# A change to a kernel

A Trainium2 kernel in raw Bass. Each change is traced through the code before it is run; then its result is given, and at the end why.

## The inputs

From the reference program:

~~~python
D_MODEL = 1024
BATCH = 1
SEQ = 512
DEPTH = 1
DEC_BATCH = 8
DEC_SEQ = 8
PAST_LEN = 4096
PAGE_SIZE = 128
N_META = 16
D_LRU = 1024
LRU_BLOCKS = 16
LRU_BW = D_LRU // LRU_BLOCKS
LRU_CONV = 4
LRU_C = 8.0
ML_HEADS = 4
D_ML = 1024
ML_DH = D_ML // ML_HEADS
MLSTM_CHUNK = 64
D_FF = 2816
FFN_CONV = 3
N_IN = D_LRU + 4 * D_ML + 2 * ML_HEADS + 2 * D_MODEL
EPS = 1e-6
kernel_name = "hawk_mlstm_parallel_gated_convffn_step"
~~~

The reference program's inputs, by name, type and shape:

~~~text
x_prompt: float32 [1, 512, 1024]
x_sample: float32 [8, 8, 1024]
state_lru_conv: float32 [1, 8, 3, 1024]
state_lru_h: float32 [1, 8, 1024]
state_mlstm_C: float32 [1, 8, 4, 256, 256]
state_mlstm_n: float32 [1, 8, 4, 256]
state_mlstm_m: float32 [1, 8, 4]
state_ffn_conv: float32 [1, 8, 2, 5632]
meta_tokens: float32 [16, 1024]
norm1_g: float32 [1, 1024]
w_in: float32 [1, 1024, 7176]
b_in: float32 [1, 7176]
lru_conv_w: float32 [1, 4, 1024]
lru_conv_b: float32 [1, 1024]
lru_w_r: float32 [1, 16, 64, 64]
lru_b_r: float32 [1, 1024]
lru_w_i: float32 [1, 16, 64, 64]
lru_b_i: float32 [1, 1024]
lru_lambda: float32 [1, 1024]
mlstm_head_g: float32 [1, 1024]
w_branch_a: float32 [1, 1024, 1024]
w_branch_b: float32 [1, 1024, 1024]
w_out: float32 [1, 1024, 1024]
norm2_g: float32 [1, 1024]
w_up: float32 [1, 1024, 5632]
ffn_conv_w: float32 [1, 3, 5632]
ffn_conv_b: float32 [1, 5632]
w_down: float32 [1, 2816, 1024]
final_g: float32 [1024]
~~~

## The kernel

This version passes the check below. Parts that the changes do not touch are left out, as marked.

~~~python
import numpy as np
import concourse.bass as bass
from concourse import mybir
from contextlib import ExitStack
F32 = mybir.dt.float32
F32R = mybir.dt.float32r
ALU = mybir.AluOpType
ACT = mybir.ActivationFunctionType
AX = mybir.AxisListType
ds = bass.ds
D = 1024
P = 128
KT = D // P
SEQ, META = 512, 16
TP = SEQ + META
NB, LS = 8, 8
T = TP + NB * LS
M0 = META - 2
HALF = M0 + 2 * P
BEGIN = 512 - HALF
HALF_D = T // 2
TD = T - META
TT = -(-T // P)
# ... lines 24 to 27 left out
LW, FW = 4, 3
FF = 2816
UPT = 2 * FF // P
HK = FF // P // 2
# ... lines 32 to 40 left out
COL_GA = COL_F + HEADS
COL_GB = COL_GA + D
C_N1, C_N2, C_BIN, C_BGA, C_BGB, C_CW, C_CB, C_BR, C_BI = 0, 8, 16, 56, 64, 72, 104, 112, 120
C_LAM, C_HG, C_H0 = 128, 136, 144
C_NS, C_FCB, C_FG = 256, 320, 364
# ... lines 46 to 48 left out
NROW = 15
COL_GROUPS = ((0, 8), (8, NROW))
ROWS = [128, 80, 116, 88, 44, 96, 96] + [88] * 8
B_GATE, B_U, B_GA, B_HEAD0, B_WA = 0, 1, 9, 17, 25
# ... lines 53 to 57 left out
B_HALF = 2 * HK + 8
B_END = B_FFN + 2 * B_HALF
# ... lines 60 to 67 stand in the diff
GATE_W = 32 + HEADS
def job(n):
    f, part = n % 8, n // 8
    return (f, 0, SPLIT) if part == 0 else (f, SPLIT, T)
PARTS = (1, 2, 0, 3)
TILES, T_NEXT = {}, T_HEAD0
for h_ in range(-1, HEADS):
    names = [("proj", h_ + 1, n_) for n_ in range(8)]
    for name_ in names:
        TILES[name_] = T_NEXT
        T_NEXT += 1
# ... lines 79 to 88 stand in the diff
UGR = LW - 1 + LS
UW = US + UGR * NB
UN = UW - (LW - 1)
UH = UN // 2
# ... lines 93 to 98 stand in the diff
TW = TT * P
PAIR = 2 * LS
# ... lines 101 to 113 left out
TB = 4 * T
SLOT = 4 * HK * P
WS = P + 16
# ... lines 117 to 122 left out
CV_N = SEQ + UG * NB
# ... lines 124 to 139 left out
        self.eng, self.sem, self.base, self.n = eng, sem, 0, 0
# ... lines 141 to 144 left out
    def wait(self):
        self.eng.wait_ge(self.sem, self.base + self.n)
# ... lines 147 to 166 left out
def hybrid_layer(nc, a, o):
    w_in, b_in = a["w_in"][0], a["b_in"][0]
    ctx = ExitStack()
    with ctx:
        base = 16512
        def sb(name, shape, off, dt=F32):
            return nc.alloc_sbuf_tensor_at(name, shape, dt, offset=base + off)
        def sem(name):
            return ctx.enter_context(nc.semaphore(name))
        o_a = 6 * SLOT
        o_c = o_a + 16 * TB + LINE
        o_b = o_c + 8 * TB
        o_h = o_b + 8 * TB
        o_p = o_h + 85568
        stage = sb("stage", [P, 2, HK * P], 0)
        whi = sb("whi", [P, 2, HK * P], 2 * SLOT, F32R)
        wlo = sb("wlo", [P, 2, HK * P], 4 * SLOT, F32R)
        def shifted(name, off):
            return sb(name, [P, 8 * T + 2], off, F32R)[:, 2:].rearrange("p (k t) -> p k t", t=T)
        def early(x, kk, t1):
            return bass.AP(x.tensor, x.offset + T * kk - 2, [x.ap[0], [1, t1 + 2]])
# ... lines 188 to 190 left out
        xh, xl = x_split[:, 0:8], x_split[:, 8:16]
        merged = sb("merged", [P, 8, T], o_c)
        hb = sb("hb", [P, 8, T], o_b)
        gs = sb("gate_scratch", [HEADS, 6, T], o_b)
        sq_tok = [sb(f"sq_tok{j}", [P, D], o_b + 4 * D * j) for j in range(2)]
# ... lines 196 to 204 stand in the diff
        def head_slot(name, shape, off):
            return [sb(f"{name}{s}", shape, o_h + SB * s + off) for s in range(2)]
# ... lines 207 to 265 left out
        pr = sb("product", [P, TD], o_c + 3 * TB + 8 * D)
        whi3 = sb("whi_third", [P, HK * P], o_p - 2 * SLOT - 64, F32R)
# ... lines 268 to 275 stand in the diff
        def gate_rows_of(ap, j):
            return bass.AP(ap.tensor, ap.offset + 32 * j, [ap.ap[0], [HEADS, 2], [1, HEADS]])
        def spaced(w):
            return w[:, 0:KT * WS].rearrange("p (k m) -> p k m", m=WS)[:, :, 0:P]
        def packed(ap):
            return ap.rearrange("p (k m) -> p k m", m=P)
# ... lines 282 to 289 left out
        cols = sb("cols", [P, NROW * P], o_p)
        r = o_p + 512 * NROW
        ident = sb("ident", [P, P], r)
        ones = sb("ones", [P, P], r + 512)
# ... lines 294 to 304 left out
        lam = [misc[:, 40 + 8 * n:48 + 8 * n] for n in range(6)]
# ... lines 306 to 319 left out
        ring = ctx.enter_context(nc.psum_tensor("ring", [P, 2, 2, 512], F32))
        bank = ctx.enter_context(nc.psum_tensor("bank", [P, 4, 512], F32))
        wide = [ring[:, s].rearrange("p h t -> p (h t)") for s in range(2)]
# ... lines 323 to 330 left out
        def bank2(s):
            return bank[:, 2 * s:2 * s + 2].rearrange("p h t -> p (h t)")
        def of(z, t0=0, t1=T):
            return z[:, BEGIN + t0:BEGIN + t1]
        def of_down(z, t0, t1=T):
# ... lines 336 to 341 stand in the diff
            return (m0, HALF), (HALF, T)
        def ffn_out(n):
# ... lines 344 to 349 left out
        w_loaded = [sem("w_loaded0"), sem("w_loaded1")]
        w_hi, w_lo = sem("w_hi"), sem("w_lo")
        tile_done, tile_evicted = sem("tile_done"), sem("tile_evicted")
        x_in = [sem(f"x_in{i}") for i in range(TT)]
# ... lines 354 to 362 stand in the diff
        lam_abs, lam_exp, gate_abs, gate_exp, gates_ready = (
            sem("lam_abs"), sem("lam_exp"), sem("gate_abs"), sem("gate_exp"), sem("gates_ready"))
# ... lines 365 to 411 left out
        def _(sp):
            def kview(w, kt_):
                return w.rearrange("(k p) m -> p k m", p=P)
            def load(b, slot, src, c0, k0=0, kn=KT):
                sp.dma_start(stage[:, slot, 0:kn * P].rearrange("p (k m) -> p k m", m=P),
                             src.rearrange("(k p) m -> p k m", p=P)[:, k0:k0 + kn, c0]
                             ).then_inc(w_loaded[slot], 16)
            def stream(b0, src, c0):
                def pair(i):
                    for j in range(2):
                        b = b0 + 2 * i + j
                        sp.wait_ge(w_lo, b - 1)
# ... lines 424 to 427 left out
            def load_tile(dst, sems, i):
                if i == 0:
                    sp.dma_start(dst[0:META, 0], meta).then_inc(sems[0], 16)
                    sp.dma_start(dst[META:P, 0], xp[0:P - META]).then_inc(sems[0], 16)
                elif i < TT - 1:
                    sp.dma_start(dst[:, i], xp[P * i - META:P * i - META + P]).then_inc(sems[i], 16)
# ... lines 434 to 444 stand in the diff
            load(2, 0, w_in, slice(P, 2 * P))
            sp.wait_ge(bd_zero, 1)
            for hf in range(2):
                lo_, hi_ = slice(BW * hf, BW * hf + BW), slice(BW - BW * hf, 2 * BW - BW * hf)
                wr, wi = (a[n][0].rearrange("(p two) c d -> two c p d", two=2)[hf] for n in ("lru_w_r", "lru_w_i"))
# ... lines 450 to 455 stand in the diff
                    (2, 64, aview(a["ffn_conv_b"][0])), (2, 108, aview(a["final_g"])),
                    (3, 0, a["ffn_conv_w"][0, 0:2].rearrange("j (f c) -> (j f) c", c=P)),
                    (4, 0, aview(a["ffn_conv_w"][0, 2])),
                    (5, 0, a["state_lru_conv"][0, 0:4].rearrange("b j (f c) -> (b j f) c", c=P)),
# ... lines 460 to 473 stand in the diff
                return D * (1 + part) + DH * h + P * j
            def main_load(g):
                b = B_U + g
                sp.wait_ge(w_lo, b - 1)
                if g < 16:
                    c0 = P * g if g < 8 else COL_GA + P * (g - 8)
                    load(b, b % 2, w_in, slice(c0, c0 + P))
                elif g < 24:
                    c0 = head_col(g - 16)
                    load(b, b % 2, w_in, slice(c0, c0 + P))
                else:
# ... lines 485 to 490 stand in the diff
                sp.dma_start(us[p % 2][BW:P, :], uc[0:BW, p]).then_inc(us_in[p % 2], 16)
# ... lines 492 to 521 left out
            def head_load(n):
                b = B_HEAD + n
                if n < 8 * HEADS:
                    c0 = head_col(n)
                else:
                    c0 = COL_GB + P * (n - 8 * HEADS)
# ... lines 528 to 688 left out
        def _(pool):
# ... lines 690 to 705 left out
            st.wait()
            for b in range(NB):
                c0 = 2 * PAIR * (b // 2) + PAIR + LS * (b % 2)
# ... lines 709 to 713 left out
            st.wait()
            for j in range(1, 4):
                st(pool.memset(mask[2 * PAIR * j:2 * PAIR * j + PAIR, 1, :], NEG))
            st.wait()
            def lo(b, slot, n):
                pool.wait_ge(w_hi, b)
                pool.tensor_tensor(spaced(wlo[:, slot]), packed(stage[:, slot, 0:n]), spaced(whi[:, slot]).bitcast(F32),
                                   ALU.subtract).then_inc(w_lo, 1)
            def los(b0, n, size):
# ... lines 723 to 750 stand in the diff
            st(pool.memset(vt[1][:, :, DH:VW], 1.0))
            st(pool.memset(q[0][:, :, 0:M0], 0.0))
            st.wait()
# ... lines 754 to 756 left out
            pool.wait_ge(w_lo, B_WB + 2)
            los(B_WB + 2, B_FFN - B_WB - 2, D)
            for i in range(2 * B_HALF):
                b = B_FFN + i
                w_, l_ = ffn_weight(i)
                pool.wait_ge(w_hi, b)
                if i % B_HALF < 2 * HK:
                    pool.tensor_tensor(spaced(l_), packed(stage[:, b % 2, 0:D]), spaced(w_).bitcast(F32), ALU.subtract
                                       ).then_inc(w_lo, 1)
                else:
                    pool.tensor_tensor(l_, stage[:, b % 2, :], w_.bitcast(F32), ALU.subtract).then_inc(w_lo, 1)
        @block.scalar
        def _(act):
            st = Chain(act, act_step)
            def hi(b, slot, n, t, loaded):
                act.wait_ge(w_loaded[slot], loaded)
                if t is not None:
                    act.wait_ge(tile_done, t)
                act.activation(spaced(whi[:, slot]), packed(stage[:, slot, 0:n]), ACT.Copy).then_inc(w_hi, 1)
            def loads_of(b):
                return 16 * ((b + 1) // 2)
# ... lines 778 to 791 left out
            for r0, src in ((72, a["lru_conv_w"][0].rearrange("j (f c) -> (j f) c", c=P)),
                            (104, aview(a["lru_conv_b"][0])), (112, aview(a["lru_b_r"][0])),
                            (120, aview(a["lru_b_i"][0]))):
                act.dma_start(rows[r0:r0 + src.shape[0], 0], src).then_inc(rows_in[0], 16)
            def square_tile(i):
                n = P if i < TT - 1 else LAST
                act.wait_ge(x_in[i], 32 if i in (0, TT - 1) else 16)
                if i:
                    st.wait()
                st(act.activation(sq_tok[0][0:n, :], x_tok[0:n, i], ACT.Square, accum_out=ss[0:n, i:i + 1]))
                st.wait()
            def rms_of(i):
                n = P if i < TT - 1 else LAST
                if i % 2:
                    act.wait_ge(x_sq, i // 2 + 1)
                act.activation(rms[0:n, i:i + 1], ss[0:n, i:i + 1], ACT.Sqrt, scale=1.0 / D,
                               bias=eps[0:n]).then_inc(rms_done, 1)
# ... lines 809 to 832 stand in the diff
            act.activation(cols[:, C_N1:C_N1 + 8], ring_bank(3)[:, 0:8], ACT.Copy).then_inc(tile_evicted, 1)
# ... lines 834 to 870 stand in the diff
                return ap.rearrange("p (h t) -> p h t", h=2)
            def lru_sigmoids(p):
                if p:
# ... lines 874 to 882 left out
                st.wait()
                st(act.activation(th[p % 2][:, :], rg[:, :], ACT.Tanh, scale=negc[:, p:p + 1]))
            def lru_decay(p):
                act.activation(u[:, p, 0:UN], rg[:, :], ACT.Exp, scale=negc[:, p:p + 1]).then_inc(lru_exp, 1)
            def lru_root(p):
                act.wait_ge(lru_q, p + 1)
                act.activation(th[p % 2][:, :], th[p % 2][:, :], ACT.Sqrt, scale=-1.0).then_inc(lru_sq, 1)
# ... lines 890 to 895 left out
            def lru_period(g):
                for p in range(8):
                    if LRU_EXP[p] == g:
                        lru_decay(p)
                if g == LRU_EXP[7]:
                    act.wait_ge(gate_abs, 1)
                    act.activation(gs[:, 2, :], gs[:, 2, :], ACT.Exp, scale=-1.0).then_inc(gate_exp, 1)
                for p in range(8):
                    if LRU_ROOT[p] == g:
                        lru_root(p)
                for p in range(8):
                    if LRU_TURN[p] == g:
                        lru_sigmoids(p)
                for p in range(8):
                    if LRU_SPLIT[p] == g:
# ... lines 911 to 917 stand in the diff
                act.wait_ge(tile_evicted, t)
                act.activation(u[:, g, US:UW].rearrange("p (b l) -> p b l", l=UGR)[:, :, LW - 1:],
                               of(z, TP).rearrange("p (b l) -> p b l", l=LS), ACT.Identity, bias=bias
# ... lines 921 to 927 left out
            def project(n):
                h, part, j = n // 8, PARTS[n % 8 // 2], n % 2
# ... lines 930 to 940 left out
                bias = cols[:, C_BIN + 8 * (part + 1) + 2 * h + j:][:, 0:1]
                if part == 1 + 1 and h >= 2:
                    act.wait_ge(c_out[6 + j], 16 * (h - 1))
                if part in (1, 2):
# ... lines 945 to 948 left out
                    act.activation(late_pairs(dst[:, j, N0:TW]), grouped(of(z, N0), PAIR),
                                   ACT.Identity, bias=bias).then_inc(tile_evicted, 1)
# ... lines 951 to 954 left out
            def spread(h):
# ... lines 956 to 958 left out
                for c in range(TT):
                    wc = wt[s][:, P * c:P * c + P]
                    act.activation(wc, wc, ACT.Exp, bias=gT[:, 4 * c + h:4 * c + h + 1]).then_inc(w_done, 1)
                act.wait_ge(eg_in[s], 16 * (h // 2 + 1))
                act.activation(ebcs[s][:, :], ebcs[s][:, :], ACT.Exp).then_inc(e_done, 1)
            def gate_evict():
                act.wait_ge(gate_rows_in, 48)
                act.wait_ge(gate_summed, 1)
# ... lines 967 to 976 stand in the diff
                if g < 8:
                    evict_u(g)
                elif g < 16:
                    f = g - 8
                    if f == 0:
                        act.wait_ge(x_spill, 16)
# ... lines 983 to 985 left out
                elif g == 24:
                    act.wait_ge(lc_done, 1)
                    st(act.activation(conv_out[:, :], bank2(0)[0:27, :], ACT.Copy))
                    act.activation(h_out[:, :], bank2(1)[0:72, 0:P], ACT.Copy).then_inc(lc_ready, 1)
            act.wait_ge(gt_done, 1)
            act.activation(guard, bank[:, 3, 0:4 * TT], ACT.Exp, scale=-1.0).then_inc(guard_ready, 1)
# ... lines 992 to 1139 left out
        def _(dve):
            st = Chain(dve, dve_step)
            stt, ts, tt, cpy = dve.scalar_tensor_tensor, dve.tensor_scalar, dve.tensor_tensor, dve.tensor_copy
            def mul_add(out, in0, scalar, in1, op0=ALU.mult, op1=ALU.add):
                return stt(out=out, in0=in0, scalar=scalar, in1=in1, op0=op0, op1=op1)
            def square_tile(i, count):
                n = P if i < TT - 1 else LAST
                dve.wait_ge(x_in[i], 16 if i < TT - 1 else 32)
                dve.wait_ge(const_done, 2)
                if count:
                    dve.wait_ge(x_sq, count)
                stt(out=sq_tok[1][0:n, :], in0=x_tok[0:n, i], scalar=1.0, in1=x_tok[0:n, i], op0=ALU.mult,
                    op1=ALU.mult, accum_out=ss[0:n, i:i + 1]).then_inc(x_sq, 1)
            def rms_diag(i, roots):
                n = P if i < TT - 1 else LAST
# ... lines 1155 to 1204 stand in the diff
                st.link(dve.reciprocal(z2, z))
                st.link(tt(z, y, z2, ALU.mult))
# ... lines 1207 to 1215 left out
            dve.wait_ge(tile_evicted, T_COLS2 + 1)
            st(ts(qb, cols[:, C_BIN + 8:C_BIN + 16], 1.0 / 16, None, ALU.mult))
            for g in range(2):
                hist = cols[:, C_LC[g]:C_LC[g] + 96].rearrange("p (b l f) -> p f b l", l=LW - 1, f=8)
                for b in range(4):
                    q0 = US + UGR * (4 * g + b)
                    st(cpy(u[:, :, q0:q0 + LW - 1], hist[:, :, b, :]))
# ... lines 1223 to 1231 stand in the diff
                st.link(ts(lam[4], L_, -1.0, 0.0, ALU.mult, ALU.max))
                st.link(tt(lam[4], lam[4], lam[1], ALU.add))
# ... lines 1234 to 1240 stand in the diff
                st(cpy(ulast[:, f, :].rearrange("p (n l) -> p n l", l=LW - 1),
                       u[:, f, US - UGR:UW].rearrange("p (n l) -> p n l", l=UGR)[:, :, LS:]))
# ... lines 1243 to 1245 left out
                mul_add(uc[:, f], u[:, f, LW - 1:UW], w[LW - 1], uc[:, f]).then_inc(conv_done, 1)
# ... lines 1247 to 1317 left out
            def gates_inter():
                A, M = yy, s4
# ... lines 1320 to 1677 left out
        def _(pe):
            def begin(t):
                if not isinstance(t, int) or t >= 2:
                    pe.wait_ge(tile_evicted, t - 1)
            def split_product(z, slot, kn, xh_, xl_, wait_k=None, ks=None, weight=None, m0=0):
                wh, wl = weight or (whi[:, slot], wlo[:, slot])
                for kk in ks or range(kn):
                    if wait_k:
                        wait_k(kk)
                    for m, (w, x) in enumerate(((wh, xh_), (wh, xl_), (wl, xh_))):
                        for t0, t1 in halves(m0):
                            x_ = x[:, kk, t0:t1] if t0 else early(x, kk, t1)
# ... lines 1690 to 1701 stand in the diff
            pe.transpose(ring_bank(3)[:, 0:8], rows[0:8, 0, :], ident[0:8, 0:8]).then_inc(tile_done, 1)
            def keep_clock(count):
# ... lines 1704 to 1712 stand in the diff
                f, t0, t1 = job(n)
                for i in tiles:
                    m = P if i < TT - 1 else LAST
                    pe.wait_ge(x_in[i], 32 if i in (0, TT - 1) else 16)
# ... lines 1717 to 1733 stand in the diff
                        last = pe.matmul(bank[32 * j:32 * j + 32, 2 + hf, 0:T // 2], gate_w[:, kk, :],
                                         x_raw[:, kk, T // 2 * hf:T // 2 * hf + T // 2], start=kk < 4, stop=kk >= 4,
                                         tile_position=(0, 32 * j), skip_group_check=True)
                last.then_inc(gate_psum, 1)
            def gate_sums():
                pe.wait_ge(gate_sel_ready, 1)
                pe.wait_ge(gate_scaled, 1)
                for hf in range(2):
# ... lines 1742 to 1750 stand in the diff
                    pe.wait_ge(tile_evicted, T_COLS + 1)
                turn(n, [0])
            for n in range(4):
                turn(n, [1]).then_inc(tile_done, 1)
            def rms_rows(part):
# ... lines 1756 to 1768 stand in the diff
                turn(n, tiles).then_inc(tile_done, 1)
            def late_turn(n):
# ... lines 1771 to 1800 stand in the diff
                if p:
# ... lines 1802 to 1808 stand in the diff
                        for hf in range(2):
                            last = pe.matmul(bank[:, 2 * g + hf, 0:UH], bd[g][:, p, :], uc[:, p, UH * hf:UH * hf + UH],
# ... lines 1811 to 1814 left out
                A, B = slice(0, BW), slice(BW, P)
                for hf in range(2):
                    c_ = slice(UH * hf, UH * hf + UH)
                    for g, k_, m_ in ((0, A, A), (0, B, B), (1, A, B), (1, B, A)):
                        x_ = us[p % 2][k_, c_] if g else uc[k_, p, c_]
# ... lines 1820 to 1832 stand in the diff
                    pe.wait_ge(w_lo, b + 1)
# ... lines 1834 to 1837 left out
                m0 = 0 if h < HEADS and PARTS[n // 2] in (1, 2) else M0
                last = split_product(wide[proj_slot(h, n)], b % 2, KT, xh, xl, ks=ks, m0=m0)
                if ks[-1] == KT - 1:
                    last.then_inc(tile_done, 1)
# ... lines 1842 to 2101 left out
~~~

## The check

Each version is built for the chip and then run in the instruction-level simulator with its race detector on. The run must end, and the outputs must be finite and agree with the reference within bounds. A version can fail by a data race, a semaphore race, a deadlock, NaN or inf, wrong values, a read of memory that it has not written, or a refusal by the build. The simulator fills memory that was never written with NaN and refuses most reads of bytes that still belong to an earlier tile.

## Change 1, to the kernel above

~~~diff
--- before.py
+++ after.py
@@ -60,8 +60,10 @@
 T_COLS = 0
 T_XN = 1
 XN = 16
-T_COLS2 = T_XN + XN
-T_U = T_COLS2 + 2
+RAW = 3
+T_RAW = T_XN + XN
+T_COLS2 = T_RAW + 2
+T_U = T_COLS2
 T_GA = T_U + 8
 T_HEAD0 = T_GA + 8
 SPLIT = 2 * P
@@ -79,10 +81,10 @@
     if h_ < 0:
         T_WA = T_NEXT
         T_NEXT += 8
-LRU_TURN = (3, 6, 9, 11, 13, 15, 17, 19)
-LRU_EXP = (4, 7, 10, 12, 14, 16, 18, 20)
-LRU_ROOT = (5, 8, 12, 14, 16, 18, 21, 21)
-LRU_SPLIT = (6, 9, 13, 15, 17, 19, 22, 23)
+LRU_TURN = (5, 7, 9, 11, 13, 15, 17, 19)
+LRU_EXP = (6, 8, 10, 12, 14, 16, 18, 20)
+LRU_ROOT = (8, 10, 12, 14, 16, 18, 21, 21)
+LRU_SPLIT = (9, 11, 13, 15, 17, 19, 22, 23)
 LRU_SWAP = (0, 6, 7, 9, 12, 14, 16, 18)
 U0 = LW - 1
 US = U0 + TP
@@ -93,6 +95,8 @@
 def proj_slot(h, n):
     return TILES["proj", h, n] % 2 if h else (T_HEAD0 + n) % 2
 def main_tile(g):
+    if g < 2:
+        return T_RAW + g
     if g < 16:
         return T_U + g
     return TILES["proj", 0, g - 16] if g < 24 else T_WA + g - 24
@@ -196,9 +200,9 @@
         resid = sb("resid", [P, 8, T], o_b)
         x_raw = sb("x_raw", [P, 8, T], o_c)
         diag = [sb(f"rms_diag{i}", [P, P], o_b + 8 * D + 512 * i) for i in range(TT)]
-        xn_full = [sb(f"xn_full{i}", [P, T - SPLIT], o_b + 8 * D + 512 * TT + 4 * (T - SPLIT) * i) for i in range(6)]
-        assert 8 * D + 512 * TT + 24 * (T - SPLIT) <= 8 * TB
+        assert 8 * D + 512 * TT <= 8 * TB
         x_tok = sb("x_tok", [P, TT, D], o_h)
+        xn = sb("xn", [P, 8, T], o_h)
         rrow = sb("rms_row", [P, T], o_h + 4 * D * TT)
         SB = 6 * TB + 10272 + 384
         assert 4 * D * TT + TB <= SB
@@ -268,8 +272,8 @@
         wlo3 = sb("wlo_third", [P, HK * P], o_p - SLOT - 64, F32R)
         assert r + 72 * UPT <= o_p - 2 * SLOT - 64
         gate_in_w = stage[:, 0, D + 296:D + 296 + 8 * KT].rearrange("p (k c) -> p k c", c=8)
-        gate_w = sb("gate_w", [P, KT, 32], o_p - 2 * SLOT - 64)
-        gate_sel = sb("gate_sel", [P, GATE_W], o_p - SLOT - 64)
+        gate_w = sb("gate_w", [P, KT, 32], o_b + 8 * D + 512 * TT)
+        gate_sel = sb("gate_sel", [P, GATE_W], o_b + 8 * D + 512 * TT + 128 * KT)
         gate_z = sb("gate_z", [P, T], o_b + 7 * TB)
         def by_halves(ap):
             return ap.rearrange("p (h t) -> p h t", h=2)
@@ -336,6 +340,10 @@
             return z[:, 512 - HALF_D + t0:512 - HALF_D + t1]
         def of_first(z, t0=0, t1=T):
             return z[:, SPLIT + t0:SPLIT + t1]
+        def z_raw(g):
+            return bank2(g)[:, SPLIT - BEGIN:] if g < 2 else wide[(T_U + g) % 2]
+        def spread_bank(part):
+            return ring[:, (T_U + 3) % 2, part]
         def ring_bank(n):
             return ring[:, n % 4 // 2, n % 2]
         def halves(m0):
@@ -354,9 +362,11 @@
         rows_in = [sem("rows_in0"), sem("rows_in1")]
         gate_rows_in, x2_in = sem("gate_in"), sem("x2_in")
         const_done, xn_hi = sem("const_done"), sem("xn_hi")
-        n1_in, gate_w_in, raw_done, diag_done, rb_psum, rb_ready, xn_lo, xn_lo_b, x_spill = (
-            sem("n1_in"), sem("gate_w_in"), sem("raw_done"), sem("diag_done"), sem("rb_psum"), sem("rb_ready"),
+        n1_in, gate_w_in, diag_done, rb_psum, rb_ready, xn_lo, xn_lo_b, x_spill = (
+            sem("n1_in"), sem("gate_w_in"), sem("diag_done"), sem("rb_psum"), sem("rb_ready"),
             sem("xn_lo"), sem("xn_lo_b"), sem("x_spill"))
+        xr_hi, xr_lo, xr_scaled, xn_scaled, x_used, u_ready = (
+            sem("xr_hi"), sem("xr_lo"), sem("xr_scaled"), sem("xn_scaled"), sem("x_used"), sem("u_ready"))
         rms_done, x_sq = sem("rms_done"), sem("x_sq")
         gate_sel_ready, gate_psum, gate_scaled, gate_summed, gate_evicted = (
             sem("gate_sel_ready"), sem("gate_psum"), sem("gate_scaled"), sem("gate_summed"), sem("gate_evicted"))
@@ -434,11 +444,13 @@
                 else:
                     sp.dma_start(dst[0:TAIL, i], xp[SEQ - TAIL:SEQ]).then_inc(sems[i], 16)
                     sp.dma_start(dst[TAIL:LAST, i], xs).then_inc(sems[i], 16)
-            for i in range(TT):
+            for i in range(2):
+                load_tile(x_tok, x_in, i)
+            load(1, 1, w_in, slice(0, P))
+            for i in range(2, TT):
                 load_tile(x_tok, x_in, i)
             sp.dma_start(gate_in_w, w_in.rearrange("(k p) m -> p k m", p=P)[:, :, COL_I:COL_I + 2 * HEADS]
                          ).then_inc(gate_w_in, 16)
-            load(1, 1, w_in, slice(0, P))
             def params(arrived, group):
                 for rtile, r0, src in group:
                     sp.dma_start(rows[r0:r0 + src.shape[0], rtile], src).then_inc(arrived, 16)
@@ -450,6 +462,8 @@
                 sp.dma_start(bd[0][lo_, :, lo_], wr).then_inc(bd_in, 16)
                 sp.dma_start(bd[1][lo_, 0:1, lo_], wi[:, 0:1]).then_inc(bd_in, 16)
                 sp.dma_start(bd[1][hi_, 1:8, lo_], wi[:, 1:8]).then_inc(bd_in, 16)
+            sp.wait_ge(w_lo, 1)
+            load(3, 1, w_in, slice(2 * P, 3 * P))
             params(rows_in[1], ((1, 0, aview(a["lru_lambda"][0])), (1, 8, aview(a["mlstm_head_g"][0])),
                     (1, 16, a["state_lru_h"][0].rearrange("b (f c) -> (b f) c", c=P)),
                     (2, 0, a["state_mlstm_n"][0].rearrange("b h (i c) -> (b h i) c", c=P)),
@@ -460,14 +474,12 @@
                     (6, 0, a["state_lru_conv"][0, 4:8].rearrange("b j (f c) -> (b j f) c", c=P))))
             sp.dma_start(rows[0:2 * UPT, 7:7 + NB],
                          a["state_ffn_conv"][0].rearrange("b j (f c) -> (j f) b c", c=P)).then_inc(rows_in[1], 16)
-            sp.wait_ge(w_lo, 2)
-            load(3, 1, w_in, slice(2 * P, 3 * P))
             sp.wait_ge(const_done, 2)
             sp.dma_start(gbias[:, 0:1], b_in[COL_I:COL_F].rearrange("(h o) -> h o", o=1)).then_inc(gate_rows_in, 16)
             sp.dma_start(gbias[:, 1:2], b_in[COL_F:COL_GA].rearrange("(h o) -> h o", o=1)).then_inc(gate_rows_in, 16)
             with nc.allow_non_contiguous_dma(reason="32 single values"):
                 sp.dma_start(mst, a["state_mlstm_m"][0].rearrange("b h -> h b")).then_inc(gate_rows_in, 16)
-            sp.wait_ge(raw_done, XN)
+            sp.wait_ge(tile_evicted, T_XN + XN)
             sp.dma_start(xdram, flat(x_raw[:, :, :])).then_inc(x_spill, 16)
             def head_col(n):
                 h, part, j = n // 8, PARTS[n % 8 // 2], n % 2
@@ -485,6 +497,8 @@
                     load(b, b % 2, a["w_branch_a"][0], slice(P * (g - 24), P * (g - 24) + P))
             def swap_halves(p):
                 sp.wait_ge(conv_done, p + 1)
+                if p <= 1:
+                    sp.wait_ge(xn_lo, 2)
                 if p >= 3:
                     sp.wait_ge(lru_ps, p - 1)
                 sp.dma_start(us[p % 2][0:BW, :], uc[BW:P, p]).then_inc(us_in[p % 2], 16)
@@ -723,28 +737,30 @@
                 with pool.Fori(0, n // 2) as i:
                     for j in range(2):
                         lo(b0 + 2 * i + j, (b0 + j) % 2, size)
-            def xn_low(n):
-                f, t0, t1 = job(n)
-                pool.wait_ge(xn_hi, n + 1)
-                pool.tensor_tensor(xl[:, f, t0:t1], xn_full[n % 6][:, 0:t1 - t0], xh[:, f, t0:t1].bitcast(F32),
-                                   ALU.subtract).then_inc(xn_lo, 1)
-            xn_low(0)
-            xn_low(1)
+            lo(1, 1, D)
             pool.wait_ge(gate_w_in, 16)
             pool.wait_ge(tile_evicted, T_COLS + 1)
             pool.tensor_tensor(gate_w[:, :, 0:2 * HEADS], gate_in_w,
                                cols[:, C_N1:C_N1 + KT].rearrange("p (k o) -> p k o", o=1).to_broadcast([P, KT, 2 * HEADS]),
                                ALU.mult).then_inc(w_lo, 1)
-            for n in range(2, 8):
-                xn_low(n)
             sel_ = gate_sel[:, :]
             sel = bass.AP(sel_.tensor, sel_.offset, [sel_.ap[0], [32, 2], [1, HEADS]])
             st.link(pool.tensor_tensor(sel, gate_rows_of(ident[:, :], 0), gate_rows_of(ident[:, :], 1), ALU.add))
             st.link(pool.tensor_tensor(sel, sel, gate_rows_of(ident[:, :], 2), ALU.add))
             pool.tensor_tensor(sel, sel, gate_rows_of(ident[:, :], 3), ALU.add).then_inc(gate_sel_ready, 1)
-            pool.wait_ge(w_lo, 2)
             lo(2, 0, D)
-            los(3, B_WA + 5, D)
+            pool.wait_ge(w_hi, 3)
+            pool.tensor_tensor(spaced(wlo3), packed(stage[:, 1, 0:D]), spaced(whi3).bitcast(F32), ALU.subtract
+                               ).then_inc(w_lo, 1)
+            pool.wait_ge(tile_evicted, T_XN + XN)
+            pool.wait_ge(rb_ready, 2)
+            for f in range(5, 8):
+                pool.tensor_tensor(xn[:, f], x_raw[:, f], rrow[:, :], ALU.mult).then_inc(xr_scaled, 1)
+            lo(4, 0, D)
+            for f in range(2):
+                pool.wait_ge(xn_hi, f + 1)
+                pool.tensor_tensor(xl[:, f], xn[:, f], xh[:, f].bitcast(F32), ALU.subtract).then_inc(xn_lo, 1)
+            los(5, B_WA + 3, D)
             pool.wait_ge(lru_h, 8)
             pool.wait_ge(lru_ps, 8)
             st(pool.memset(vt[0][:, :, DH:VW], 1.0))
@@ -809,24 +825,47 @@
             def raw_copy(n):
                 f, t0, t1 = job(n)
                 act.wait_ge(tile_done, T_XN + n + 1)
-                act.activation(x_raw[:, f, t0:t1], ring_bank(n)[:, 0:t1 - t0], ACT.Copy).then_inc(raw_done, 1)
+                act.wait_ge(tile_evicted, T_XN + n)
+                act.activation(x_raw[:, f, t0:t1], ring_bank(n)[:, 0:t1 - t0], ACT.Copy).then_inc(tile_evicted, 1)
             def row_copy(part):
                 t0, t1 = (0, SPLIT) if part == 0 else (SPLIT, T)
                 act.wait_ge(rb_psum, part + 1)
-                act.activation(rrow[:, t0:t1], bank[:, 3 - part, 0:t1 - t0], ACT.Copy).then_inc(rb_ready, 1)
-            def xn_high(n):
+                act.activation(rrow[:, t0:t1], spread_bank(part)[:, 0:t1 - t0], ACT.Copy).then_inc(rb_ready, 1)
+            def raw_high(n):
                 f, t0, t1 = job(n)
                 act.wait_ge(tile_evicted, T_XN + n + 1)
-                act.activation(xh[:, f, t0:t1], xn_full[n % 6][:, 0:t1 - t0], ACT.Copy).then_inc(xn_hi, 1)
-            def columns(t, m0, m1):
+                act.activation(xh[:, f, t0:t1], x_raw[:, f, t0:t1], ACT.Copy, scale=cols[:, C_N1 + f:C_N1 + f + 1]
+                               ).then_inc(xr_hi, 1)
+            def xn_high(f):
+                if f < 6:
+                    act.wait_ge(x_used, f + 2)
+                else:
+                    act.wait_ge(tile_done, T_U + 3)
+                if f < 5:
+                    act.wait_ge(xn_scaled, f + 1)
+                    act.activation(xh[:, f], xn[:, f], ACT.Copy).then_inc(xn_hi, 1)
+                else:
+                    act.wait_ge(xr_scaled, f - 4)
+                    act.activation(xh[:, f], xn[:, f], ACT.Copy, scale=cols[:, C_N1 + f:C_N1 + f + 1]).then_inc(xn_hi, 1)
+            def columns(n, z):
+                t, (m0, m1) = T_COLS2 + n, COL_GROUPS[n]
+                act.wait_ge(tile_evicted, t)
                 act.wait_ge(tile_done, t + 1)
                 for m in range(m0, m1):
-                    ins = act.activation(cols[:, P * m:P * m + ROWS[m]],
-                                         wide[t % 2][:, P * (m - m0):P * (m - m0) + ROWS[m]], ACT.Copy)
+                    c0 = 0 if m else C_N2
+                    ins = act.activation(cols[:, P * m + c0:P * m + ROWS[m]],
+                                         z[:, P * (m - m0) + c0:P * (m - m0) + ROWS[m]], ACT.Copy)
                     if m < m1 - 1:
                         st(ins)
                     else:
                         ins.then_inc(tile_evicted, 1)
+            def add_bias(g):
+                bias = cols[:, C_BIN + g:C_BIN + g + 1]
+                act.wait_ge(tile_evicted, (T_RAW if g < 2 else T_U) + g + 1)
+                prompt = u[:, g, U0:US]
+                sample = u[:, g, US:UW].rearrange("p (b l) -> p b l", l=UGR)[:, :, LW - 1:]
+                st(act.activation(prompt, prompt, ACT.Identity, bias=bias))
+                act.activation(sample, sample, ACT.Identity, bias=bias).then_inc(u_ready, 1)
             square_tile(0)
             rms_of(0)
             act.wait_ge(tile_done, T_COLS + 1)
@@ -834,37 +873,27 @@
             for n in range(4):
                 raw_copy(n)
             rms_of(1)
+            hi(1, 1, D, None, 16)
+            for n in range(8):
+                raw_high(n)
+            square_tile(2)
+            for n in range(8, 12):
+                raw_copy(n)
+            raw_high(8)
+            raw_high(9)
+            hi(2, 0, D, None, loads_of(2))
+            for n in range(10, XN):
+                raw_high(n)
+            act.wait_ge(w_loaded[1], loads_of(3))
+            act.activation(spaced(whi3), packed(stage[:, 1, 0:D]), ACT.Copy).then_inc(w_hi, 1)
+            square_tile(4)
+            for i in range(2, TT):
+                rms_of(i)
             row_copy(0)
-            square_tile(2)
-            rms_of(2)
-            for n in range(2):
-                xn_high(n)
-                raw_copy(n + 4)
-            square_tile(4)
-            rms_of(4)
-            rms_of(3)
-            for n in (2, 3):
-                xn_high(n)
-                raw_copy(n + 4)
-            hi(1, 1, D, None, 16)
             row_copy(1)
-            xn_high(4)
-            xn_high(5)
-            raw_copy(8)
-            raw_copy(9)
-            xn_high(6)
-            xn_high(7)
-            raw_copy(10)
-            raw_copy(11)
-            for n in range(8, 12):
-                xn_high(n)
-                raw_copy(n + 4)
-            for n in range(12, XN):
-                xn_high(n)
-            hi(2, 0, D, None, loads_of(2))
-            for n in range(2):
-                act.wait_ge(tile_evicted, T_COLS2 + n)
-                columns(T_COLS2 + n, *COL_GROUPS[n])
+            hi(4, 0, D, T_RAW + 2, loads_of(4))
+            columns(0, wide[(T_U + 3) % 2])
+            columns(1, bank2(0))
             act.wait_ge(lam_abs, 1)
             act.activation(lam[0], lam[0], ACT.Exp, scale=-1.0).then_inc(lam_exp, 1)
             def hu(ap):
@@ -911,7 +940,7 @@
                         lru_split(p)
             def evict_u(g):
                 t = T_U + g
-                z = bank2(0)[:, SPLIT - BEGIN:] if g == 0 else wide[t % 2]
+                z = wide[t % 2]
                 bias = cols[:, C_BIN + g:C_BIN + g + 1]
                 act.wait_ge(tile_done, t + 1)
                 st(act.activation(u[:, g, U0:US], of(z, 0, TP), ACT.Identity, bias=bias))
@@ -967,10 +996,16 @@
                 st(act.activation(by_halves(gs[:, 0, :]), bank[0:HEADS, 2:4, 0:T // 2], ACT.Identity, bias=gbias[:, 0:1]))
                 act.activation(by_halves(gs[:, 1, :]), bank[32:32 + HEADS, 2:4, 0:T // 2], ACT.Copy
                                ).then_inc(gate_evicted, 1)
-            for g in range(31):
-                if g:
-                    lru_period(g)
-                if g == 2:
+            for f in range(4):
+                xn_high(f)
+            hi(5, 1, D, T_RAW + 1, loads_of(5))
+            for f in range(4, 8):
+                xn_high(f)
+            for g in range(RAW):
+                add_bias(g)
+            for g in range(RAW, 31):
+                lru_period(g)
+                if g == 4:
                     gate_evict()
                 main_hi(g)
                 t = main_tile(g)
@@ -1155,50 +1190,65 @@
                 dve.wait_ge(rms_done, roots)
                 st.link(dve.reciprocal(rms[0:n, i:i + 1], rms[0:n, i:i + 1]))
                 ts(diag[i][0:n, 0:n], ident[0:n, 0:n], rms[0:n, i:i + 1], None, ALU.mult).then_inc(diag_done, 1)
-            def xn_scaled(n):
+            def raw_copy(n):
                 f, t0, t1 = job(n)
-                dve.wait_ge(rb_ready, n // 8 + 1)
-                dve.wait_ge(raw_done, n + 1)
-                if 6 <= n < 14:
-                    dve.wait_ge(xn_lo, n - 5)
-                elif n >= 14:
-                    dve.wait_ge(xn_lo_b, n - 13)
-                mul_add(xn_full[n % 6][:, 0:t1 - t0], ring_bank(n)[:, 0:t1 - t0], cols[:, C_N1 + f:C_N1 + f + 1],
-                        rrow[:, t0:t1], ALU.mult, ALU.mult).then_inc(tile_evicted, 1)
-            def xn_low(n):
+                dve.wait_ge(tile_done, T_XN + n + 1)
+                dve.wait_ge(tile_evicted, T_XN + n)
+                cpy(x_raw[:, f, t0:t1], ring_bank(n)[:, 0:t1 - t0]).then_inc(tile_evicted, 1)
+            def raw_low(n):
                 f, t0, t1 = job(n)
-                dve.wait_ge(xn_hi, n + 1)
-                tt(xl[:, f, t0:t1], xn_full[n % 6][:, 0:t1 - t0], xh[:, f, t0:t1].bitcast(F32), ALU.subtract
-                   ).then_inc(xn_lo_b, 1)
+                dve.wait_ge(xr_hi, n + 1)
+                mul_add(xl[:, f, t0:t1], x_raw[:, f, t0:t1], cols[:, C_N1 + f:C_N1 + f + 1], xh[:, f, t0:t1].bitcast(F32),
+                        ALU.mult, ALU.subtract).then_inc(xr_lo, 1)
+            def u_scaled(g):
+                t = (T_RAW if g < 2 else T_U) + g
+                z = z_raw(g)
+                dve.wait_ge(tile_done, t + 1)
+                dve.wait_ge(tile_evicted, t)
+                st(tt(u[:, g, U0:US], of(z, 0, TP), rrow[:, 0:TP], ALU.mult))
+                st.wait()
+                tt(u[:, g, US:UW].rearrange("p (b l) -> p b l", l=UGR)[:, :, LW - 1:],
+                   of(z, TP).rearrange("p (b l) -> p b l", l=LS), rrow[:, TP:T].rearrange("p (b l) -> p b l", l=LS),
+                   ALU.mult).then_inc(tile_evicted, 1)
+            def xn_low(f):
+                dve.wait_ge(xn_hi, f + 1)
+                if f < 5:
+                    tt(xl[:, f], xn[:, f], xh[:, f].bitcast(F32), ALU.subtract).then_inc(xn_lo_b, 1)
+                else:
+                    mul_add(xl[:, f], xn[:, f], cols[:, C_N1 + f:C_N1 + f + 1], xh[:, f].bitcast(F32),
+                            ALU.mult, ALU.subtract).then_inc(xn_lo_b, 1)
             st.link(dve.memset(bd[0][:, :, :], 0.0))
             dve.memset(bd[1][:, :, :], 0.0).then_inc(bd_zero, 1)
             dve.wait_ge(const_done, 2)
             rms_diag(0, 1)
             square_tile(1, 0)
+            for n in range(4, 8):
+                raw_copy(n)
             rms_diag(1, 2)
-            dve.wait_ge(tile_evicted, T_XN)
-            for n in range(4):
-                xn_scaled(n)
+            for n in range(8):
+                raw_low(n)
             square_tile(3, 1)
-            rms_diag(2, 3)
-            rms_diag(3, 5)
-            rms_diag(4, 5)
-            for n in range(4, 8):
-                xn_scaled(n)
-            dve.wait_ge(w_hi, 1)
-            dve.wait_ge(w_lo, 1)
-            tt(spaced(wlo[:, 1]), packed(stage[:, 1, 0:D]), spaced(whi[:, 1]).bitcast(F32), ALU.subtract).then_inc(w_lo, 1)
-            xn_scaled(8)
-            xn_scaled(9)
-            xn_low(8)
-            xn_scaled(10)
-            xn_low(9)
-            xn_scaled(11)
-            for n in range(10, 14):
-                xn_low(n)
-                xn_scaled(n + 2)
-            for n in (14, 15):
-                xn_low(n)
+            for n in range(12, XN):
+                raw_copy(n)
+                if n > 13:
+                    raw_low(n - 6)
+            for n in range(10, XN):
+                raw_low(n)
+            for i in range(2, TT):
+                rms_diag(i, i + 1)
+            dve.wait_ge(rb_ready, 2)
+            u_scaled(0)
+            u_scaled(1)
+            for f in range(5):
+                mul_add(xn[:, f], x_raw[:, f], cols[:, C_N1 + f:C_N1 + f + 1], rrow[:, :], ALU.mult, ALU.mult
+                        ).then_inc(xn_scaled, 1)
+            u_scaled(2)
+            xn_low(2)
+            xn_low(3)
+            dve.wait_ge(gate_psum, 1)
+            tt(by_halves(gate_z[:, :]), bank[:, 2:4, 0:T // 2], by_halves(rrow[:, :]), ALU.mult).then_inc(gate_scaled, 1)
+            for f in range(4, 8):
+                xn_low(f)
             st(dve.memset(u[:, :, 0:LW - 1], 0.0))
             def log1p_first(y, z, z2, p):
                 st.link(ts(z, y, 2.0, None, ALU.add))
@@ -1223,9 +1273,6 @@
             def lru_rates():
                 L_ = cols[:, C_LAM:C_LAM + 8]
                 mul_add(lam[0], L_, -1.0, L_, ALU.mult, ALU.max).then_inc(lam_abs, 1)
-                dve.wait_ge(gate_psum, 1)
-                dve.wait_ge(rb_ready, 2)
-                tt(by_halves(gate_z[:, :]), bank[:, 2:4, 0:T // 2], by_halves(rrow[:, :]), ALU.mult).then_inc(gate_scaled, 1)
                 dve.wait_ge(lam_exp, 1)
                 log1p_first(*lam[0:4])
                 log1p_rest(*lam[0:4])
@@ -1234,7 +1281,10 @@
                 ts(negc, lam[4], -LRU_C, None, ALU.mult).then_inc(negc_ready, 1)
                 st(cpy(nst[:, 1:NS, :], cols[:, C_NS:C_NS + 64].rearrange("p (b n) -> p b n", n=8)))
             def conv(f):
-                dve.wait_ge(tile_evicted, T_U + 1 + f)
+                if f < RAW:
+                    dve.wait_ge(u_ready, f + 1)
+                else:
+                    dve.wait_ge(tile_evicted, T_U + 1 + f)
                 if f == 0:
                     st.wait()
                 w = [cols[:, C_CW + 8 * m + f:C_CW + 8 * m + f + 1] for m in range(LW)]
@@ -1690,12 +1740,9 @@
                             last = pe.matmul(of(z, t0 or -2, t1), w[:, kk * WS:kk * WS + P], x_,
                                              start=kk == 0 and m == 0, stop=kk == kn - 1 and m == 2)
                 return last
-            def gemm(b, t, bslot, tslot, kn, xh_, xl_, wait_k=None, m0=M0, free=None):
+            def gemm(b, t, bslot, tslot, kn, xh_, xl_, wait_k=None, m0=M0):
                 pe.wait_ge(w_lo, b + 1)
-                if free is None:
-                    begin(t)
-                else:
-                    pe.wait_ge(tile_evicted, free)
+                begin(t)
                 split_product(wide[tslot], bslot, kn, xh_, xl_, wait_k, m0=m0).then_inc(tile_done, 1)
             pe.wait_ge(const_done, 2)
             pe.wait_ge(n1_in, 16)
@@ -1704,9 +1751,9 @@
                 for _ in range(count):
                     pe.transpose(bank[:, 0, 0:P], ident[:, :], ident[:, :])
             keep_clock(10)
-            def row_transposes(t, m0, m1):
+            def row_transposes(z, m0, m1):
                 for m in range(m0, m1):
-                    last = pe.transpose(wide[t % 2][:, P * (m - m0):P * (m - m0) + ROWS[m]],
+                    last = pe.transpose(z[:, P * (m - m0):P * (m - m0) + ROWS[m]],
                                         rows[0:ROWS[m], m, :], ident[0:ROWS[m], 0:ROWS[m]])
                 last.then_inc(tile_done, 1)
             def turn(n, tiles):
@@ -1717,17 +1764,18 @@
                     last = pe.transpose(ring_bank(n)[:, P * i - t0:P * i - t0 + m], x_tok[0:m, i, P * f:P * f + P],
                                         ident[0:m, 0:m])
                 return last
-            def part_step(z, M, step, wh, wl, kk, part):
-                f, t0, t1 = job(8 * part + kk)
-                pe.wait_ge(xn_lo_b if part else xn_lo, kk + 1)
-                for m, (w, x) in enumerate(((wh, xh), (wh, xl), (wl, xh))):
-                    last = pe.matmul(of_first(z, t0, t1)[0:M], w[:, step * kk:step * kk + M], x[:, f, t0:t1],
+            def raw_step(g, part, kk):
+                n = 8 * part + kk
+                f, t0, t1 = job(n)
+                slot = (B_U + g) % 2
+                pe.wait_ge(w_lo, 3 if g else 1)
+                pe.wait_ge(xr_lo, n + 1)
+                for m, (w, x) in enumerate(((whi, xh), (whi, xl), (wlo, xh))):
+                    last = pe.matmul(of_first(bank2(g), t0, t1), w[:, slot, WS * kk:WS * kk + P], x[:, f, t0:t1],
                                      start=kk == 0 and m == 0, stop=kk == KT - 1 and m == 2)
                 return last
             def gate_products():
-                pe.wait_ge(w_lo, 1)
-                pe.wait_ge(raw_done, XN)
-                pe.wait_ge(rb_ready, 2)
+                pe.wait_ge(tile_evicted, T_RAW + 2)
                 for hf in range(2):
                     for kk in range(KT):
                         j = kk % 4
@@ -1742,9 +1790,6 @@
                     last = pe.matmul(bank[0:GATE_W, 2 + hf, 0:T // 2], gate_sel[:, :],
                                      gate_z[:, T // 2 * hf:T // 2 * hf + T // 2], start=True, stop=True)
                 last.then_inc(gate_summed, 1)
-            def first_step(part, kk):
-                pe.wait_ge(w_lo, 2)
-                return part_step(bank2(0), P, WS, whi[:, 1], wlo[:, 1], kk, part)
             for n in range(4):
                 if n == 3:
                     keep_clock(4)
@@ -1756,13 +1801,10 @@
                 tiles = range(2) if part == 0 else range(2, TT)
                 for i in tiles:
                     m = P if i < TT - 1 else LAST
-                    if i == 1:
-                        keep_clock(5)
                     pe.wait_ge(diag_done, i + 1)
-                    last = pe.matmul(bank[:, 3 - part, P * (i - tiles[0]):P * (i - tiles[0]) + m], ones[0:m, :],
+                    last = pe.matmul(spread_bank(part)[:, P * (i - tiles[0]):P * (i - tiles[0]) + m], ones[0:m, :],
                                      diag[i][0:m, 0:m], start=i == tiles[0], stop=True, skip_group_check=True)
                 last.then_inc(rb_psum, 1)
-            rms_rows(0)
             keep_clock(6)
             def next_turn(n, tiles):
                 pe.wait_ge(tile_evicted, T_XN + n - 3)
@@ -1771,30 +1813,41 @@
                 next_turn(n, range(2, TT))
             for n in range(4, 8):
                 next_turn(n, range(2))
-            keep_clock(10)
-            rms_rows(1)
+            keep_clock(12)
+            for kk in range(4):
+                raw_step(0, 0, kk)
             for n in range(8, 12):
                 late_turn(n)
-            first_step(0, 0)
-            first_step(0, 1)
-            late_turn(12)
-            first_step(0, 2)
-            first_step(0, 3)
-            late_turn(13)
-            first_step(0, 4)
-            first_step(0, 5)
-            late_turn(14)
-            first_step(0, 6)
-            first_step(0, 7)
-            late_turn(15)
-            for kk in range(7):
-                first_step(1, kk)
-            pe.wait_ge(rows_in[0], 16 * 7)
-            pe.wait_ge(rows_in[1], 16 * 11)
-            pe.wait_ge(tile_evicted, T_COLS2)
-            for n in range(2):
-                row_transposes(T_COLS2 + n, *COL_GROUPS[n])
-            first_step(1, 7).then_inc(tile_done, 1)
+            for kk in range(4, 8):
+                raw_step(0, 0, kk)
+            for n in range(12, 16):
+                late_turn(n)
+            for kk in range(4):
+                raw_step(0, 1, kk)
+            for kk in range(4):
+                raw_step(1, 0, 2 * kk)
+                raw_step(1, 0, 2 * kk + 1)
+                last = raw_step(0, 1, 4 + kk)
+            last.then_inc(tile_done, 1)
+            for kk in range(8):
+                last = raw_step(1, 1, kk)
+            last.then_inc(tile_done, 1)
+            pe.wait_ge(w_lo, 4)
+            pe.wait_ge(tile_evicted, T_XN + XN)
+            for kk in range(KT):
+                last = split_product(wide[(T_U + 2) % 2], None, KT, xh, xl, ks=[kk], weight=(whi3[:, :], wlo3[:, :]), m0=0)
+                last.then_inc(x_used if kk < KT - 1 else tile_done, 1)
+                if kk == 0:
+                    rms_rows(0)
+                    rms_rows(1)
+                elif kk == 4:
+                    pe.wait_ge(rows_in[0], 16 * 7)
+                    pe.wait_ge(rows_in[1], 16 * 11)
+                    pe.wait_ge(rb_ready, 2)
+                    row_transposes(wide[(T_U + 3) % 2], *COL_GROUPS[0])
+                elif kk == 6:
+                    pe.wait_ge(tile_evicted, T_RAW + 1)
+                    row_transposes(bank2(0), *COL_GROUPS[1])
             gate_products()
             def lru_gates(p):
                 pe.wait_ge(conv_done, p + 1)
@@ -1802,7 +1855,7 @@
                     pe.wait_ge(lru_sig, p)
                 else:
                     pe.wait_ge(bd_in, 96)
-                    pe.wait_ge(tile_evicted, T_U + 1)
+                    pe.wait_ge(tile_evicted, T_COLS2 + 2)
                     pe.wait_ge(gate_evicted, 1)
                 if p == 0:
                     for g in range(2):
@@ -1820,13 +1873,18 @@
                         last = pe.matmul(bank[m_, 2 * g + hf, 0:UH], bd[g][k_, p, m_], x_, start=True, stop=True,
                                          tile_position=(k_.start, m_.start), skip_group_check=True)
                 last.then_inc(lru_ps, 1)
-            for g in range(1, 16):
+            def xn_split(kk):
+                if kk < 2:
+                    pe.wait_ge(xn_lo, kk + 1)
+                else:
+                    pe.wait_ge(xn_lo_b, kk - 1)
+            for g in range(RAW, 16):
                 if g in LRU_TURN:
                     lru_gates(LRU_TURN.index(g))
-                elif g == 2:
+                elif g == 4:
                     gate_sums()
-                gemm(B_U + g, T_U + g, (B_U + g) % 2, (T_U + g) % 2, KT, xh, xl, m0=0 if g < 8 else M0,
-                     free=T_COLS2 + 2 if g == 1 else None)
+                gemm(B_U + g, T_U + g, (B_U + g) % 2, (T_U + g) % 2, KT, xh, xl, xn_split if g == RAW else None,
+                     m0=0 if g < 8 else M0)
             def fill(h, n, ks=range(KT)):
                 b, t = (B_HEAD if h else B_HEAD0) + 8 * h + n, TILES["proj", h, n]
                 if ks[0] == 0:
~~~

### Trace

1. Hunks in order.
 - Tile constants: RAW=3, T_RAW=17, T_COLS2=19, T_U=19; LRU schedules; main_tile.
 - SBUF: xn_full removed; xn [P,8,T] laid over x_tok at o_h; gate_w and gate_sel moved into o_b; z_raw and spread_bank views of bank and ring.
 - Semaphores: raw_done out; xr_hi, xr_lo, xr_scaled, xn_scaled, x_used, u_ready in.
 - SP: load order; swap_halves gains a wait.
 - Pool: lo(1), gate_w, lo(2), wlo3, xn f=5..7, xn_low 0 and 1.
 - ACT: raw_copy, raw_high, xn_high, columns, add_bias; main loop starts at g=3.
 - DVE: raw_copy, raw_low, u_scaled, xn, xn_low; gate_z moved out of lru_rates.
 - PE: raw_step, g=2 with whi3/wlo3, interleaved rows and transposes.

2. Is space kept? T=592 and TB=2368, so xn takes 18944 bytes inside x_tok's 20480, below rrow. gate_w is at o_b+8192+2560=10752, 1024 bytes long; gate_sel follows at 11776, 36*4=144 bytes; gate_z starts at 16576. diag ends at 10752. These are disjoint.

3. Can xn overwrite x_tok while it is still read? DVE writes it after `dve.wait_ge(rb_ready, 2)`. The row copies on ACT come after square_tile(4), and the diag chain behind them needs every square. Pool also waits `tile_evicted, T_XN + XN`, so the last transposes are done. PE's transposes are likewise behind rb_ready, since rms_rows follows a wait on 17 evictions. This is ordered.

4. w_lo: lo(1) gives 1, gate_w 2, lo(2) 3, wlo3 4, lo(4) 5, then los(5, 28) runs on. raw_step waits 1 for g=0 and 3 for g=1; g=2 waits 4; gemm(b=4) waits 5. All these increments are now Pool's. w_hi: hi(1), hi(2), whi3, hi(4), hi(5) give 1..5, matching Pool's waits. Removing gate_products' w_lo wait is covered by PE's earlier wait for 4.

5. tile_done: 1 after the first column tile, 17 after the turns, 18 and 19 after raw 0 and 1, 20 at kk=4, 21 at kk=6, 22 at kk=7. tile_evicted: raw_copy n waits 1+n, so ACT and DVE hand the count over in order up to 17; u_scaled(0) gives 18, u_scaled(1) 19, columns 20 and 21, u_scaled(2) 22. evict_u's `act.wait_ge(tile_evicted, t)` keeps the next step, 23, behind it. The count agrees everywhere.

6. Banks. For raw g=0, part 0 fills columns 256..511 of bank2(0) and part 1 fills 512..847, one physical bank each, each with its own start. g=2 uses wide[21%2=1]; rms_rows and column group 0 use wide[0], the transposes behind `rb_ready, 2`. Column group 1 reuses bank2(0) behind `tile_evicted, T_RAW + 1` = 18. gate_products uses banks 2 and 3 behind 19. lru_gates(0) waits 21. No two engines meet in a bank here.

7. Does overwriting xh disturb g=2? `early` reads two elements of the preceding chunk, so chunk f is free only after kk=f+1. xn_high(f) waits x_used f+2, which is kk=f+1 complete; f=5 waits 7, the largest value reached; f=6 and 7 wait tile_done 22. The Trainium skill's TensorE page states that MATMULs start and complete in program order, so the count covers earlier steps. That suspicion closes.

8. First phase of engine order, run by hand. ACT copies 0..3, DVE copies 4..7 after square_tile(1); ACT raw_high 0..7, DVE raw_low 0..7; PE raw_step(0,0,0..3) needs xr_lo 4 and w_lo 1; turns 8..11 go to ACT, 12..15 to DVE. Each wait has an earlier producer. On PE, g=2 kk=0 needs w_lo 4: ACT's whi3 needs load(3), which SP issues after w_lo 1. rms_rows needs diag 0..4, for which ACT runs rms_of(2..4) before row_copy. This moves forward.

9. Second phase on ACT, in program order: row_copy(0), row_copy(1), hi(4), columns(0), columns(1), then the unchanged lines `act.wait_ge(lam_abs, 1)` and the Exp that increments lam_exp, at the top level of the ACT body. Only much later come `for f in range(4): xn_high(f)`. So every increment of xn_hi stands behind lam_abs ≥ 1.

10. Who increments lam_abs? The printed line is in DVE's lru_rates: `mul_add(lam[0], L_, -1.0, L_, ALU.mult, ALU.max).then_inc(lam_abs, 1)`. The function is defined after the xn_low calls, so it cannot be called before them. What does DVE do first? `u_scaled(2)`, then `xn_low(2)`, whose first line is `dve.wait_ge(xn_hi, f + 1)`, that is xn_hi ≥ 3.

11. Values at the stop: ACT has finished columns(1) (tile_evicted 21) and DVE u_scaled(2) (22). ACT waits for lam_abs=1, which is 0. DVE waits for xn_hi=3, which is 0. Each producer is behind the other's wait on an in-order instruction stream. Could an ACT xn_high run sooner? The hunk from columns through `def hu` is contiguous and holds no such call. Could DVE reach lru_rates sooner? Lines 1155 to 1204 are printed whole in the diff, and the memset of u, log1p_first and the lru_rates definition all follow the xn_low calls. Could lam_abs be raised by another engine? No printed line does so; unseen lines would have to hold a second producer of |lambda|.

12. Did the removed code hold this cycle? Before, xn_high was issued on ACT ahead of columns and the lam_abs wait, so DVE's xn_low was served first. The move to after the definitions creates the cycle.

13. Among what else hangs: Pool stops in its first subtraction into xl (f = 0) on xn_hi 1, and PE stops in gemm(3) on xn_lo. PE has by then run gate_products, but DVE does not reach `gate_psum`.

14. Remaining places. swap_halves' `xn_lo, 2` orders us against Pool's reads of xn 0 and 1; the layouts of us, u and uc are left out. whi3 and wlo3 are used earlier than before, and their neighbours in o_h are left out too. add_bias reads u behind DVE's st.wait and tile_evicted. columns skips cols 0..7 through `c0 = C_N2`, so the norm column under read stays intact.

15. Weighing: the cycle ACT(lam_abs) → DVE(xn_hi) → ACT is certain on every schedule and is met before the conv phase. Accesses before it trace as ordered where visible. The forecast is a deadlock.

Verdict before the run: it deadlocks (chance of passing: 3 in 100).

### Result

The version deadlocked.

~~~text
DeadlockException: Deadlock detected!
simulate(): machine quiescent with 55 timeline(s) still parked — deadlock:
  core 0 I-1229: parked on SemWait { wait: SyncWait { sync_type: semaphore, id: 138, ant_name: Some("lam_abs"), wait_mode: sem_ge_imm, wait_value: Some(1), wait_reg: None }, receive_overhead_ns: 8 }
  core 0 I-188: parked on SemWait { wait: SyncWait { sync_type: semaphore, id: 103, ant_name: Some("w_lo"), wait_mode: sem_ge_imm, wait_value: Some(6), wait_reg: None }, receive_overhead_ns: 0 }
  core 0 I-2513: parked on SemWait { wait: SyncWait { sync_type: semaphore, id: 116, ant_name: Some("xn_hi"), wait_mode: sem_ge_imm, wait_value: Some(3), wait_reg: None }, receive_overhead_ns: 7 }
[cut]
~~~

## Trying a fix

Steps 9 to 11 found this fault. In the message, which is cut, I-1229 waiting for `lam_abs` 1 is ACT's wait, and I-2513 waiting for `xn_hi` 3 is DVE's `xn_low(2)`. I-188 at `w_lo` 6 is downstream, likely SP. The repair must place ACT's `lam_abs` wait behind every `xn_high`.

~~~diff
--- before.py
+++ after.py
@@ -895,6 +895,4 @@
             columns(0, wide[(T_U + 3) % 2])
             columns(1, bank2(0))
-            act.wait_ge(lam_abs, 1)
-            act.activation(lam[0], lam[0], ACT.Exp, scale=-1.0).then_inc(lam_exp, 1)
             def hu(ap):
                 return ap.rearrange("p (h t) -> p h t", h=2)
@@ -1004,4 +1002,6 @@
             for g in range(RAW):
                 add_bias(g)
+            act.wait_ge(lam_abs, 1)
+            act.activation(lam[0], lam[0], ACT.Exp, scale=-1.0).then_inc(lam_exp, 1)
             for g in range(RAW, 31):
                 lru_period(g)
~~~

ACT now issues all eight `xn_high` and three `add_bias` before it waits for `lam_abs`, and these need only earlier PE, Pool, SP and DVE steps. DVE can therefore finish `xn_low` and reach `lru_rates`; `lam_exp` still precedes `lru_period`. No count changes. The remaining risk is a race or stall in the conv phase that the deadlock hid, since the layouts of `u`, `uc` and `us` are left out. A pass is more likely than not. Chance of passing: 75 in 100.

The patched version failed with a data race.

~~~text
RaceCondition: Single-core race (core 0)
READ(x_split_52) without proper synchronization with prior op WRITE(x_split_52) which is Activation instruction #72, but this READ is only synchronized with Activation instructions through #64.
Prior Instruction I-1254 : ACT Activation wait:S[xr_scaled]>=3 out=[dt.float32r@x_split_52_set+4146:[[9474, 128], [1, 592]]] in=[dt.float32@xn_66_set+4144:[[4736, 128], [1, 592]], 0, dt.float32@cols_134_set+7:[[1920, 128], [1, 1]], 0] func=ActivationFunctionType.Copy  update:S[xn_hi]++1
Current Instruction I-4857 :  PE Matmult out=[dt.float32@ring_set+240:[[2048, 128], [1, 272]]] in=[dt.float32r@x_split_52_set+4736:[[9474, 128], [1, 272]], dt.float32r@whi_50_set:[[2816, 128], [1, 128]]] start_tensor_calc=False stop_tensor_calc=False tile_size=(128, 128) tile_position=(0, 0) 
~~~

### A second try, on top of the first

The first try's deadlock is gone; a race that it hid now shows. I-4857 is a PE matmul reading `x_split` from +4736, 272 wide. `x_split` has 2 leading columns, then chunks of T=592, so `xl[:, 0]` starts at 2+8*592=4738. For `t0` = 0, `early` starts two columns sooner, on the tail of `xh[:, 7]`, which spans 4146 to 4737. I-1254 is `xn_high(7)`, writing from +4146. The change made `gemm` for g=3 wait chunk by chunk: `xn_split(0)` waits only for `xn_lo` 1, which orders PE after `xn_high(0)`, not after the eighth. The repair must order chunk 0's `xl` matmul after `xn_high(7)`. Later chunks read only the tail of an `xh` or `xl` chunk already waited for.

~~~diff
--- before.py
+++ after.py
@@ -1875,4 +1875,6 @@
                 last.then_inc(lru_ps, 1)
             def xn_split(kk):
+                if kk == 0:
+                    pe.wait_ge(xn_hi, 8)
                 if kk < 2:
                     pe.wait_ge(xn_lo, kk + 1)
~~~

`xn_hi` reaches exactly 8, raised by `xn_high(7)` itself, so the two-column read is ordered after that write. No new cycle follows: ACT's eight `xn_high` need `tile_done` 22, which PE raises before g=3, and stage loads, `x_used`, `xn_scaled` and `xr_scaled`, none behind this matmul. The risk left is another hidden race in the conv phase, around `us`, `uc` or `u`, whose layouts are left out. Passing is likelier than not. Chance of passing: 76 in 100.

The patched version passed the check.

The runs confirm both orderings in the check; the patched version was not run on a chip. The patch cures both faults. It gives up the overlap of g=3's start with the remaining `xn_high`, and the first `xh` matmuls of chunk 0 wait too. "The repair must place" is false: raising `lam_abs` on DVE before `xn_low(2)` would also break the cycle. "The repair must order" is too strict as well: starting the read of `xl` chunk 0 at its own first column would also remove the racing read. "likely SP" fits the printed `main_load`, which waits for `w_lo` 6 at b = 7, though the lines that call it are left out.

## Why change 1 failed

Two rules decide. Engines that issue in order hang when each waits for an increment that the other has placed behind its own wait; and a consumer that waits chunk by chunk must wait for all that it reads, columns whose product goes unused included. The first comes from the code and the message; the Trainium skill's PSUM page calls the ScalarE and VectorE queues strict FIFO, so a chip would hang as well (not run). The second comes from `early` and the race message. By the code, the two extra columns of the product land at 240 and 241 of the ring, ahead of `BEGIN` = 242, where `of(z)` does not look. By the printed code the race therefore reaches no column that is used, and the second try's wait answers the check rather than mends a result.

Before the change, the chunkwise steps read `x[:, f, t0:t1]` without `early`, and the first `gemm` came after all of them.

The trace in hindsight. Steps 9 to 11 decided the deadlock. Recounted against the code, T = 592, tile_evicted 21 after columns(1) and 22 after `u_scaled(2)`, w_lo 5 and x_used up to 7 all hold. Step 11 excluded a second lam_abs producer only on printed lines; the deadlock settles that doubt. Step 7 followed `early` through g=2, but no step carried it to `xn_split` and g=3, where the race lay behind the cycle. Step 14 left the layouts of us, u and uc and the neighbours of whi3 and wlo3 open; the patched version passes the check with them, though the layouts themselves stay unseen.

To carry over. When work on one engine is moved behind a wait on another engine, list every wait that now stands ahead of it, and check that the engine raising that semaphore does not first wait for the moved work, directly or through another engine. When a consumer is made to wait chunk by chunk, compare each wait with the full range that the access reads.
